# Three-layer network of attention, state-space, expert and recurrent blocks on 256 tokens

A Trainium2 kernel in raw Bass, and a series of changes to it. Each change is traced through the code, then its result is given.

The kernel projects 256 tokens through weight tiles that DMA streams into a four-slot `ring`, and PE, ACT and DVE each run their own queue over shared SBUF tensors such as `AUX`, `CONV` and `PROJ`. Small matmul results pass through PSUM banks 4 to 7 as numbered `JOBS`: job n uses bank 4 + n % 4, PE raises `job_made{n % 4}`, and the engine that empties the bank raises `job_taken{n % 4}`. `open_bank` makes PE wait until every earlier job of that bank has been taken. In the state-space part, for 32 heads in 16 pairs, PE makes a row of running sums (`cr`), DVE's `segment` subtracts `cum` into a slice of `SEG`, ACT takes the Exp, DVE's `weigh` multiplies by `CB`, and PE uses the slice in the `y` matmuls, which `gate_out` empties. `decay_ready` and `ssd_w` count heads between those engines.

## The inputs

The reference program's inputs, by name, type and shape:

~~~text
x: float32 [1, 256, 1024]
c: float32 [1, 1024]
w_ada: float32 [1, 1024, 6144]
b_ada: float32 [1, 6144]
w_in: float32 [1, 1024, 10272]
conv_w: float32 [1, 4, 3072]
conv_b: float32 [1, 3072]
dt_bias: float32 [1, 32]
a_log: float32 [1, 32]
d_skip: float32 [1, 32]
ssd_norm_w: float32 [1, 2048]
lambda_q1: float32 [1, 64]
lambda_k1: float32 [1, 64]
lambda_q2: float32 [1, 64]
lambda_k2: float32 [1, 64]
da_subln_w: float32 [1, 128]
w_attn_branch: float32 [1, 1024, 1024]
w_ssd_branch: float32 [1, 2048, 1024]
w_out: float32 [1, 1024, 1024]
ln1_g: float32 [1, 1024]
ln1_b: float32 [1, 1024]
peer_w_query: float32 [1, 1024, 2048]
peer_sub_keys: float32 [1, 2, 128, 128]
peer_u: float32 [1, 16384, 1024]
peer_v: float32 [1, 16384, 1024]
ln2_g: float32 [1, 1024]
ln2_b: float32 [1, 1024]
norm_mix_g_2: float32 [2, 1024]
norm_mlp_g_2: float32 [2, 1024]
final_norm_g_2: float32 [1024]
rec_w_in_2: float32 [1, 1024, 2048]
rec_conv_w_2: float32 [1, 4, 1024]
rec_conv_b_2: float32 [1, 1024]
rec_w_a_2: float32 [1, 4, 256, 256]
rec_b_a_2: float32 [1, 1024]
rec_w_x_2: float32 [1, 4, 256, 256]
rec_b_x_2: float32 [1, 1024]
rec_lambda_2: float32 [1, 1024]
rec_w_out_2: float32 [1, 1024, 1024]
att_w_in_2: float32 [1, 1024, 1736]
att_kv_norm_g_2: float32 [1, 128]
att_w_uk_2: float32 [1, 16, 64, 128]
att_w_uv_2: float32 [1, 16, 128, 64]
att_w_o_2: float32 [1, 1024, 1024]
rel_bias_2: float32 [32, 16]
mlp_w_up_2: float32 [2, 1024, 4096]
mlp_w_down_2: float32 [2, 4096, 1024]
~~~

## The kernel

This version passes the check below. Parts that the changes do not touch are left out, as marked.

~~~python
import math
from contextlib import ExitStack
import concourse.bass as bass
import numpy as np
from concourse import mybir
F32 = mybir.dt.float32
U32 = mybir.dt.uint32
ALU = mybir.AluOpType
ACT = mybir.ActivationFunctionType
AX = mybir.AxisListType
P = 128
TOK = 256
TT = TOK // P
D = 1024
DC = D // P
COLS = 256
SLOTS = 4
TILE = DC * COLS
NEG = -3.0e38
FAR = 1.0e30
HEADS = 8
DA_SCALE = 64 ** -0.5
LAMBDA_INIT = 0.8 - 0.6 * math.exp(0.0)
SSD_HEADS = 32
GROUPS = 4
EPS = 1e-5
EPS_2 = 1e-6
ALPHA = 2.0 ** 0.25
TOPK = 16
EXPERTS = 128 * 128
RG_C = 8.0
H_ATT = 16
H_IDX = 8
ATT_SCALE = 64 ** -0.5
IDX_W_SCALE = (8 ** -0.5) * (64 ** -0.5)
KEEP = 64
BUCKETS = 32
WIDE = P + TOK
STREAM = [("q", 1, 4), ("k", 1, 4), ("v", 1, 4), ("xbc", 1, 12), ("z", 1, 8), ("g", 1, 8),
# ... lines 40 to 43 left out
def _number_tiles():
    tile, colt = 0, 0
    for name, groups, cols in STREAM:
        TILE0[name], COLT0[name] = tile, colt
        tile += groups * cols
        colt += 0 if name == "uk_uv" else cols
    return tile
N_TILES = _number_tiles()
PARAMS = [("b_ada", 48), ("conv_w", 96), ("conv_b", 24), ("ssd_norm_w", 16), ("d_skip", 16), ("subln", 1),
# ... lines 53 to 55 left out
ROWS = [("dt_bias", 32), ("a_log", 32), ("lambda_q1", 64), ("lambda_k1", 64), ("lambda_q2", 64), ("lambda_k2", 64)]
CONSTS = [("ident", P), ("ones", P), ("dist", WIDE), ("triu", TOK), ("iota", TOPK), ("flip", P)]
def offsets(table):
    at, out = 0, {}
    for name, n in table:
        out[name] = (at, at + n)
        at += n
    return out, at
def plan_jobs():
    jobs = ["mod_a"]
    jobs += [("s", 0, 0), ("s", 0, 1)]
    for h in range(HEADS):
        if h == 1:
            jobs.append("dt")
        if h == 4:
            jobs += ["mod_b", "cum0", "cum1"]
        jobs.append(("t", h))
        if h + 1 < HEADS:
            jobs += [("s", h + 1, 0), ("s", h + 1, 1)]
        jobs.append(("o", h))
    jobs += [("yn", h) for h in range(HEADS)]
    jobs += [("xs", i) for i in range(8)] + [("cb", g) for g in range(GROUPS)]
    jobs += [("cr", 0), ("cr", 1)]
    for pair in range(SSD_HEADS // 2):
        if pair + 1 < SSD_HEADS // 2:
            jobs += [("cr", 2 * pair + 2), ("cr", 2 * pair + 3)]
        jobs.append(("y", pair))
    jobs += [("gn", g) for g in range(GROUPS)]
    jobs += ["mean1", "var1"]
    jobs += [("h2", i) for i in range(4)]
    jobs += [("sc", c) for c in range(16)]
    jobs += ["mean2", "var2"]
    jobs += ["rms_mix0"] + [("rg", c) for c in range(8)] + ["rms_mlp0"]
    jobs += ["bv", "rms_mix1", "wi", "rms_c", "ctok"] + [("dot", h) for h in range(H_IDX)]
    jobs += [("ql", h) for h in range(H_ATT)]
    jobs += [("lg", 0), ("lg", 1)]
    for h in range(H_ATT):
        if h + 2 < H_ATT:
            jobs.append(("lg", h + 2))
        jobs += [("pt", h), ("ol", h)]
        if h % 2 == 1:
            jobs.append(("ot", h // 2))
    jobs += ["rms_mlp1", "rms_fin"]
    return {name: n for n, name in enumerate(jobs)}
JOBS = plan_jobs()
def beside_head(h):
    return [("xbc", t) for t in range(3 * h, 3 * h + 3)] if h < 4 else [("z", t) for t in range(2 * h - 8, 2 * h - 6)]
VALUES_BESIDE = [range(0), range(0), range(0), range(0), range(0, 2), range(2, 5), range(5, 8), range(8, 11)]
def program(nc, io):
    PO, NPAR = offsets(PARAMS)
    RO, NROW = offsets(ROWS)
    CO, NCON = offsets(CONSTS)
    ctx = ExitStack()
    with ctx:
        def sb(name, shape, dt=F32):
            return ctx.enter_context(nc.sbuf_tensor(name, shape, dt))
        sems = {}
        def S(name):
            if name not in sems:
                sems[name] = ctx.enter_context(nc.semaphore(name))
            return sems[name]
        ring = sb("ring", [P, SLOTS, TILE])
        X = sb("X", [P, DC, TOK])
        H = sb("H", [P, DC, TOK])
        PROJ = sb("PROJ", [P, 72, TOK])
        V = sb("V", [P, TT, D])
        CONV = sb("CONV", [P, 24, TOK])
        AUX = sb("AUX", [P, 32, TOK])
        SCR = sb("SCR", [P, 3840])
# ... lines 125 to 131 left out
        RS = AUX[:, 31, :]
        PS = ctx.enter_context(nc.psum_tensor("PS", [P, 8, 512], F32))
        def pc(name, i=0, n=1):
            a = PO[name][0] + i
            return par[:, a:a + n]
        def row(name):
            return rows[:, RO[name][0]:RO[name][1]]
        def cst(name, a=0, b=None):
            return con[:, CO[name][0] + a:CO[name][1] if b is None else CO[name][0] + b]
        ident, ones = cst("ident"), cst("ones")
        def flat(ap):
            return ap.rearrange("p a b -> p (a b)")
        def over(ap, n):
            return ap.rearrange("p (o k) -> p o k", o=1).broadcast_to([P, n, ap.shape[1]])
        def each(ap, n):
            return ap.rearrange("p a (b o) -> p a b o", o=1).broadcast_to([P, ap.shape[1], ap.shape[2], n])
        Q, K, Z, XBC, G = (PROJ[:, a:b, :] for a, b in ((0, 8), (8, 16), (16, 32), (32, 56), (56, 72)))
        YA, MIX, YS = PROJ[:, 0:8, :], PROJ[:, 8:16, :], PROJ[:, 32:48, :]
        SC = [[SCR[:, (2 * b + j) * WIDE:(2 * b + j + 1) * WIDE] for j in range(2)] for b in range(2)]
        AM = [SCR[:, (4 + b) * WIDE:(5 + b) * WIDE] for b in range(2)]
        AT = [SCR[:, (6 + b) * WIDE:(7 + b) * WIDE] for b in range(2)]
        AB = [SCR[:, (8 + b) * WIDE:(9 + b) * WIDE] for b in range(2)]
        adaW = AUX[:, :, :].rearrange("p (s k) n -> p s k n", s=SLOTS)
        adaE = PROJ[:, 8:40, :].rearrange("p (s k) n -> p s k n", s=SLOTS)
        def ada_done(i, s):
            return 4 * DC * i + 2 * DC * (s // 2) + 2 * (DC - 1) + s % 2 + 1
        XDT = flat(AUX[:, 0:16, :]).rearrange("p (t n) -> p t n", t=TT)
        CB = flat(AUX[:, 16:22, :]).rearrange("p (g n) -> p g n", g=GROUPS)
        SEG = flat(AUX[:, 22:28, :]).rearrange("p (b n) -> p b n", n=WIDE)
        dt_, dtA, cum, dtx, dty, dtz, arow = (dts[:, i] for i in range(7))
        def bank(job):
            return PS[:, 4 + JOBS[job] % 4, :]
        def wait_made(e, job):
            n = JOBS[job]
            e.wait_ge(S(f"job_made{n % 4}"), n // 4 + 1)
        def made(ins, job):
            ins.then_inc(S(f"job_made{JOBS[job] % 4}"), 1)
        def wait_taken(e, job):
            n = JOBS[job]
            e.wait_ge(S(f"job_taken{n % 4}"), n // 4 + 1)
        def taken(ins, job):
            ins.then_inc(S(f"job_taken{JOBS[job] % 4}"), 1)
        def open_bank(e, job):
            n = JOBS[job]
            if n >= 4:
                e.wait_ge(S(f"job_taken{n % 4}"), n // 4)
            return PS[:, 4 + n % 4, :]
        def colt(name, t):
            return COLT0[name] + t
        def acc(n, c):
            return PS[:, n % 2, c * TOK:(c + 1) * TOK]
        def wait_column(e, name, t, groups=1):
            last = TILE0[name] + t * groups + groups - 1
            e.wait_ge(S(f"tile_used{last % SLOTS}"), last // SLOTS + 1)
        def evacuated(ins, name, t):
            ins.then_inc(S(f"pair_taken{colt(name, t) % 2}"), 1)
        def wait_evacuated(e, name, t):
            n = colt(name, t)
            e.wait_ge(S(f"pair_taken{n % 2}"), 2 * (n // 2 + 1))
# ... lines 191 to 194 left out
            def __init__(self, eng, name):
                self.eng, self.sem, self.n = eng, S(name), 0
            def did(self, ins):
                ins.then_inc(self.sem, 1)
                self.n += 1
            def settle(self):
                self.eng.wait_ge(self.sem, self.n)
        UV = [flat(AUX[:, 8 * i:8 * i + 8, :]) for i in range(4)] + \
             [flat(CONV[:, 8 * i:8 * i + 8, :]) for i in range(3)] + [flat(V[:, :, :])]
        NB = len(UV)
        SPT = HEADS * TOPK
        SLOTS_ALL = TT * SPT
        ND = 4
        H2T = flat(PROJ[:, 0:8, :]).rearrange("p (t n) -> p t n", t=TT)
        QT = PROJ[:, 16:32, :]
        SCO = flat(PROJ[:, 32:48, :]).rearrange("p (t c n) -> p t c n", t=TT, c=16)
        CAND = flat(PROJ[:, 48:64, :]).rearrange("p (t n) -> p t n", t=TT)
        HOT = flat(PROJ[:, 64:66, :]).rearrange("p (j a b) -> p j a b", j=2, a=TOPK)
        TV = SCR[:, 0:512].rearrange("p (t c k) -> p t c k", t=TT, c=16)
        TI = SCR[:, 512:1024].bitcast(U32).rearrange("p (t c k) -> p t c k", t=TT, c=16)
        TIF = SCR[:, 1024:1536].rearrange("p (t c k) -> p t c k", t=TT, c=16)
        TS = SCR[:, 1536:1792].rearrange("p (t h k) -> p t h k", t=TT, h=HEADS)
        TP = SCR[:, 1792:2048].bitcast(U32).rearrange("p (t h k) -> p t h k", t=TT, h=HEADS)
        RANK = SCR[:, 2048:2080].bitcast(U32).rearrange("p (j k) -> p j k", j=2)
        RANKF = SCR[:, 2304:2336].rearrange("p (j k) -> p j k", j=2)
        KEYS = SCR[:, 2816:2848].rearrange("p (j k) -> p j k", j=2)
        EIDX = SCR[:, 3328:3584].bitcast(U32).rearrange("p (t n) -> p t n", t=TT)
        GT = SCR[:, 3584:3840].rearrange("p (t h k) -> p t h k", t=TT, h=HEADS)
        GS_ = small[:, 128:144]
        EPS_COL, EPS2_COL = small[:, 225:226], small[:, 226:227]
        H_GAIN, H_SHIFT, X_GAIN, X_SHIFT = (small[:, a:a + 8] for a in (96, 104, 112, 120))
        DOT = small[:, 176:192]
        GEL = small[:, 192:208]
        W16 = small[:, 208:224]
        PRODS = [flat(PROJ[:, 8 + 4 * i:12 + 4 * i, :]) for i in range(2)]
        DIAG = [PROJ[:, 66 + i // 2, P * (i % 2):P * (i % 2) + P] for i in range(ND)]
        gflat = GT.rearrange("p t h k -> p t (h k)")
        def slot_done(e, n):
            e.wait_ge(S(f"uv_used{n % NB}"), n // NB + 1)
        def y_chunk(t, c):
            return PS[:, (2 if t == 0 else 0) + c // 4, P * (c % 4):P * (c % 4) + P]
        GATE, XR, XCV, RR, II, AA, T1, YR = (PROJ[:, 8 * i:8 * i + 8, :] for i in range(8))
        RGW = flat(CONV[:, 0:16, :]).rearrange("p (g n i m) -> p g n i m", g=2, n=8, i=2)
        HID = PROJ[:, 0:32, :]
        RL = [PROJ[:, 32 + i, :] for i in range(8)]
        SQ2 = PROJ[:, 64:72, :]
        BIAS = flat(CONV[:, :, :]).rearrange("p (h n) -> p h n", h=H_ATT)
        QT2, QI, KI, CR, CN = PROJ[:, 0:8, :], PROJ[:, 8:12, :], PROJ[:, 12, :], PROJ[:, 13, :], PROJ[:, 14, :]
        CTOK = PROJ[:, 15, :].rearrange("p (t c) -> p t c", t=TT)
        QLAT = PROJ[:, 16:32, :]
        w8 = flat(PROJ[:, 32:56, :]).rearrange("p (n k) -> p n k", k=WIDE)
        SCW, TMP, TMP2, MSK = w8[:, 0, :], w8[:, 1, :], w8[:, 2, :], w8[:, 3, :]
        PR = [w8[:, 4 + i, :] for i in range(4)]
        PT = [w8[:, 8 + i, :] for i in range(2)]
        OL = [w8[:, 10 + i, 0:TOK] for i in range(4)]
        OT = PROJ[:, 56:64, :]
        WI = small[:, 0:16].rearrange("p (t h) -> p t h", t=TT)
        BVS = AUX[0:16, 0:2, :].rearrange("p a b -> p (a b)")
        WWI = flat(AUX[:, 2:4, :])[:, 0:64].rearrange("p (k h) -> p k h", k=DC)
        SELH = flat(AUX[:, 4:6, :])[0:BUCKETS, 0:WIDE]
        RELB = flat(AUX[:, 6:8, :])[0:BUCKETS, 0:H_ATT]
        SK = PROJ[:, 70, :].rearrange("p (j k) -> p j k", j=2)
        RGC = small[:, 16:32]
        MX, SM = small[:, 32:64], small[:, 64:96]
        def SQA(h):
            return PROJ[:, 8 + h, :]
        ukuv = ring[:, (TILE0["uk_uv"]) % SLOTS, :]
        UK = ukuv[:, 0:1024].rearrange("p (g c) -> p g c", g=8)
        UVV = ukuv[:, 1024:2048].rearrange("p (h v) -> p h v", h=H_ATT)
# ... lines 264 to 266 left out
            def load(i, s):
                sp.dma_start(ring[:, s, :], io["stream"][SLOTS * i + s]).then_inc(S(f"tile_landed{s}"), 16)
# ... lines 269 to 283 left out
        def _(pe):
            def tile_wait(name, i):
                t = TILE0[name] + i
                pe.wait_ge(S(f"tile_landed{t % SLOTS}"), 16 * (t // SLOTS + 1))
                return ring[:, t % SLOTS, :].rearrange("p (k n) -> p k n", k=DC)
            def tile_done(ins, name, i):
                ins.then_inc(S(f"tile_used{(TILE0[name] + i) % SLOTS}"), 1)
            def project(name, t, src, groups=1, ready=None):
                n = colt(name, t)
                if n >= 2:
                    pe.wait_ge(S(f"pair_taken{n % 2}"), 2 * (n // 2))
                for g in range(groups):
                    w = tile_wait(name, t * groups + g)
                    for c in range(2):
                        for k in range(DC):
                            if ready and c == 0:
                                ready(g * DC + k)
                            mm = pe.matmul(acc(n, c), w[:, k, c * P:(c + 1) * P], src[:, g * DC + k, :],
                                           start=(g == 0 and k == 0 and (c == 0 or groups == 1)),
                                           stop=(g == groups - 1 and k == DC - 1), skip_group_check=groups > 1)
                    tile_done(mm, name, t * groups + g)
            def h_from(i):
                return lambda k: pe.wait_ge(S("h_ready"), i * DC + k + 1)
            def taken_from(name):
                def ready(k):
                    n = colt(name, k // 2)
                    pe.wait_ge(S(f"pair_taken{n % 2}"), 2 * (n // 2) + k % 2 + 1)
                return ready
            def sum_chunks(job, src, n, width=TOK, ready=None):
                o = open_bank(pe, job)
                for k in range(n):
                    if ready:
                        ready(k)
                    mm = pe.matmul(o[:, 0:width], ones, src[:, k, :], start=(k == 0), stop=(k == n - 1))
                made(mm, job)
# ... lines 319 to 338 left out
            def scores(h):
                for j in range(2):
                    o = open_bank(pe, ("s", h, j))
                    q, k = Q[64 * j:64 * j + 64, h, :], K[64 * j:64 * j + 64, h, :]
                    pe.matmul(o[:, 0:P], q[:, 0:P], k[:, 0:P], start=True, stop=True)
                    mm = pe.matmul(o[:, P:WIDE], q[:, P:TOK], k[:, :], start=True, stop=True)
                    made(mm, ("s", h, j))
            def attend_transpose(h):
                o = open_bank(pe, ("t", h))
                pe.wait_ge(S("da_diff"), h + 1)
                a = AM[h % 2]
                pe.transpose(o[:, 0:P], a[:, 0:P], ident)
                pe.transpose(o[:, P:2 * P], a[:, P:2 * P], ident)
                made(pe.transpose(o[:, 2 * P:3 * P], a[:, 2 * P:3 * P], ident), ("t", h))
            def attend(h):
                o = open_bank(pe, ("o", h))
                wait_taken(pe, ("t", h))
                at = AT[h % 2]
                pe.matmul(o[:, 0:TOK], V[:, 0, h * P:(h + 1) * P], at[:, 0:TOK], start=True, stop=False)
                made(pe.matmul(o[:, P:TOK], V[:, 1, h * P:(h + 1) * P], at[:, TOK:WIDE], start=False, stop=True), ("o", h))
# ... lines 359 to 406 left out
            for g in range(GROUPS):
                o = open_bank(pe, ("cb", g))
                b, c = CONV[:, 16 + g, :], CONV[:, 20 + g, :]
                pe.matmul(o[:, 0:TOK], b[:, 0:P], c, start=True, stop=True)
                made(pe.matmul(o[:, TOK:WIDE], b[:, P:TOK], c[:, P:TOK], start=True, stop=True), ("cb", g))
            def cum_row(h):
                o = open_bank(pe, ("cr", h))
                pe.matmul(o[:, 0:TOK], dtA[:, 0, h:h + 1].broadcast_to([P, P]), cst("triu"), start=True, stop=False)
                made(pe.matmul(o[:, P:TOK], dtA[:, 1, h:h + 1].broadcast_to([P, P]), cst("triu", 0, P),
                               start=False, stop=True), ("cr", h))
            cum_row(0)
            cum_row(1)
            project("g", 2, H)
            for pair in range(SSD_HEADS // 2):
                if pair in (2, 4, 6, 8, 10):
                    project("g", 2 + pair // 2, H)
                if pair + 1 < SSD_HEADS // 2:
                    cum_row(2 * pair + 2)
                    cum_row(2 * pair + 3)
                o = open_bank(pe, ("y", pair))
                if pair == 0:
                    for i in (4, 5, 6, 7):
                        wait_taken(pe, ("xs", i))
                for e in range(2):
                    h = 2 * pair + e
                    pe.wait_ge(S("ssd_w"), h + 1)
                    w = SEG[:, h % 4, :]
                    y = o[64 * e:64 * e + 64, :]
                    pe.matmul(y[:, 0:TOK], XDT[:, 0, 64 * h:64 * h + 64], w[:, 0:TOK], start=True, stop=False)
                    mm = pe.matmul(y[:, P:TOK], XDT[:, 1, 64 * h:64 * h + 64], w[:, TOK:WIDE], start=False, stop=True)
                made(mm, ("y", pair))
            pe.wait_ge(S("ya_ready"), 1)
            for t in range(4):
                project("attn", t, YA)
            for g in range(GROUPS):
                pe.wait_ge(S("ys_square"), 4 * (g + 1))
# ... lines 443 to 459 left out
            def weigh_value(n):
                t, k, b = n // SPT, n % SPT, n % NB
                pe.wait_ge(S("diag_ready"), n + 1)
                for c in range(DC):
                    mm = pe.matmul(y_chunk(t, c), UV[b][:, D + c * P:D + (c + 1) * P], DIAG[n % ND],
                                   start=(k == 0 and c % 4 == 0), stop=(k == SPT - 1), skip_group_check=True)
                mm.then_inc(S(f"uv_used{b}"), 1)
            for t in range(8):
# ... lines 468 to 484 left out
            def rms(job, k):
                sum_chunks(job, SQ2, DC, ready=lambda c: pe.wait_ge(S("rms_square"), DC * (k - 1) + c + 1))
# ... lines 487 to 644 left out
        def _(act):
            st = Steps(act, "act_step")
            def on(*a, **k):
                st.did(act.activation(*a, **k))
            act.dma_start(rows[:, :], io["rows"]).then_inc(S("rows_landed"), 16)
            for s in range(SLOTS):
                act.dma_start(flat(adaW[:, s]), io["ada"][s]).then_inc(S(f"ada_landed{s}"), 16)
            for s in range(SLOTS):
                act.dma_start(flat(adaE[:, s]), io["ada"][SLOTS + s]).then_inc(S(f"ada_early{s}"), 16)
            act.dma_start(wdt[:, :, :], io["wdt"]).then_inc(S("wdt_landed"), 16)
            act.wait_ge(S("params_landed"), 32)
            act.activation(small[:, 240:248], pc("c", 0, 8), ACT.Silu).then_inc(S("c_ready"), 1)
            def ada_load(i):
                for s in range(SLOTS):
                    act.wait_ge(S("ada_tiles"), ada_done(i - 1 if i > 2 else 0, s))
                    act.dma_start(flat(adaW[:, s]), io["ada"][4 * i + s]).then_inc(S(f"ada_landed{s}"), 16)
            ada_load(2)
            act.wait_ge(S("h_ready"), DC)
            act.activation(X[:, :, :], X[:, :, :], ACT.Copy, scale=ALPHA).then_inc(S("x_scaled"), 1)
            act.wait_ge(S("lam_dots"), 2)
            act.activation(small[:, 18:20], small[:, 16:18], ACT.Exp).then_inc(S("lam_exp"), 1)
            def copy_out(name, t, dst):
                n = colt(name, t)
                wait_column(act, name, t)
                for c in range(2):
                    evacuated(act.activation(dst(c), acc(n, c), ACT.Copy), name, t)
# ... lines 671 to 676 left out
            def da_exp(h):
                act.wait_ge(S("da_negmax"), h + 1)
                for j in range(2):
                    for t in range(TT):
                        k = 2 * j + t
                        s = SC[h % 2][j][:, 0:P] if t == 0 else SC[h % 2][j][:, P:WIDE]
                        act.activation(s, s, ACT.Exp, bias=small[:, 8 * (h % 2) + k:8 * (h % 2) + k + 1],
                                       accum_out=small[:, 8 * (h % 2) + 4 + k:8 * (h % 2) + 5 + k]).then_inc(S("da_exp"), 1)
            dest = {"xbc": XBC, "z": Z, "g": G}
            def g_out(t):
                copy_out("g", t, lambda c: G[:, 2 * t + c, :])
            for h in range(HEADS):
# ... lines 689 to 693 left out
                wait_made(act, ("t", h))
                taken(act.activation(AT[h % 2], bank(("t", h))[:, 0:WIDE], ACT.Copy), ("t", h))
                wait_made(act, ("o", h))
                taken(act.activation(YA[:, h, :], bank(("o", h))[:, 0:TOK], ACT.Copy), ("o", h))
                if h == 2:
                    act.wait_ge(S("rows_landed"), 16)
                    on(arow[:, 0, :], row("a_log"), ACT.Exp)
                    act.wait_ge(S("dt_negabs"), 1)
                    on(flat(dty), flat(dtx), ACT.Exp)
                    st.settle()
                    act.activation(flat(dtz), flat(dty), ACT.Ln, bias=1.0).then_inc(S("dt_ln"), 1)
            for h in range(HEADS):
                if h == 0:
                    wait_taken(act, ("o", 7))
                    wait_taken(act, ("o", 6))
                    g_out(0)
                act.activation(SQA(h), YA[:, h, :], ACT.Square).then_inc(S("da_square"), 1)
            for c in range(24):
                act.wait_ge(S("conv_sum"), c + 1)
                act.activation(CONV[:, c, :], CONV[:, c, :], ACT.Silu).then_inc(S("conv_ready"), 1)
            g_out(1)
            act.activation(Z[:, :, :], Z[:, :, :], ACT.Silu).then_inc(S("z_ready"), 1)
            act.wait_ge(S("da_var"), 1)
            act.activation(MIX[:, :, :], MIX[:, :, :], ACT.Sqrt).then_inc(S("da_rstd"), 1)
            g_out(2)
            for h in range(SSD_HEADS):
                if h % 4 == 0 and 4 <= h <= 20:
                    g_out(2 + h // 4)
                wait_taken(act, ("cr", h))
                act.activation(SEG[:, h % 4, :], SEG[:, h % 4, :], ACT.Exp).then_inc(S("decay_ready"), 1)
            for c in range(0, 16, 8):
                act.activation(G[:, c:c + 8, :], G[:, c:c + 8, :], ACT.Sigmoid).then_inc(S("g_ready"), 1)
            for c in range(16):
                act.wait_ge(S("ys_gated"), c + 1)
                act.activation(CONV[:, c, :], YS[:, c, :], ACT.Square).then_inc(S("ys_square"), 1)
            act.wait_ge(S("eps_set"), 1)
            for g in range(GROUPS):
                wait_made(act, ("gn", g))
                taken(act.activation(AUX[:, 28 + g, :], bank(("gn", g))[:, 0:TOK], ACT.Sqrt, scale=1.0 / 512, bias=EPS_COL), ("gn", g))
            def norm_help(k):
                for c in range(DC):
# ... lines 735 to 739 left out
                wait_made(act, f"var{k}")
                taken(act.activation(RS[:, :], bank(f"var{k}")[:, 0:TOK], ACT.Sqrt, scale=1.0 / D, bias=EPS_COL), f"var{k}")
            norm_help(1)
            act.dma_start(PROJ[:, 70, :], io["sk"]).then_inc(S("sk_landed"), 16)
            for c in range(DC):
                act.wait_ge(S("h_ready"), DC + c + 1)
                act.activation(X[:, c, :], X[:, c, :], ACT.Identity, scale=X_GAIN[:, c:c + 1], bias=X_SHIFT[:, c:c + 1])\
                    .then_inc(S("x_scaled"), 1)
            def score_out(t):
                for c in (2 * t, 2 * t + 1):
                    wait_made(act, ("sc", c))
                    taken(act.activation(SCO[:, :, c, :], bank(("sc", c))[:, 0:TOK].rearrange("p (t n) -> p t n", t=TT),
                                         ACT.Copy), ("sc", c))
            def gate_exp(j):
                t, h = j // HEADS, j % HEADS
                act.wait_ge(S("top_shifted"), j + 1)
                act.activation(GT[:, t, h, :], GT[:, t, h, :], ACT.Exp, accum_out=GS_[:, j:j + 1]).then_inc(S("top_exp"), 1)
            def gelu(n):
                act.wait_ge(S("dot_ready"), n + 1)
                act.activation(GEL[:, n % 16:n % 16 + 1], DOT[:, n % 16:n % 16 + 1], ACT.Gelu).then_inc(S("gelu_ready"), 1)
            def weight(n):
                t, k, col = n // SPT, n % SPT, n % 16
                act.wait_ge(S("gates_ready"), n // TOPK + 1)
                act.wait_ge(S("gelu_ready"), n + 1)
                act.activation(W16[:, col:col + 1], GEL[:, col:col + 1], ACT.Copy, scale=gflat[:, t, k:k + 1])\
                    .then_inc(S("weight_ready"), 1)
                if n >= ND:
                    slot_done(act, n - ND)
                act.wait_ge(S("weight_ready"), n + 1)
                act.activation(DIAG[n % ND], ident, ACT.Copy, scale=W16[:, col:col + 1]).then_inc(S("diag_ready"), 1)
            for t in range(8):
                copy_out("query", t, lambda c: QT[:, 2 * t + c, :])
                if t == 0:
                    for i in range(4):
                        wait_made(act, ("h2", i))
                        taken(act.activation(H2T[:, i // 2, 512 * (i % 2):512 * (i % 2) + 512], bank(("h2", i)), ACT.Copy),
                              ("h2", i))
                if t:
                    score_out(t - 1)
                if t == 2:
                    gate_exp(0)
                    gate_exp(1)
                for n in VALUES_BESIDE[min(t + 1, 7)] if t < 7 else ():
                    gelu(n)
                    weight(n)
            score_out(7)
            for n in range(VALUES_BESIDE[7][-1] + 1, SLOTS_ALL):
                gelu(n)
                weight(n)
                if n % TOPK == TOPK - 1 and n // TOPK + 2 < TT * HEADS:
                    gate_exp(n // TOPK + 2)
            for b in range(NB):
                act.wait_ge(S(f"uv_used{b}"), SLOTS_ALL // NB)
            act.dma_start(flat(CONV[:, 0:16, :]), io["rgw"]).then_inc(S("rgw_landed"), 16)
            act.dma_start(WWI[:, :, :], io["wwi"]).then_inc(S("bias_consts_landed"), 16)
            act.dma_start(SELH, io["selh"]).then_inc(S("bias_consts_landed"), 16)
            act.dma_start(RELB, io["relb"]).then_inc(S("bias_consts_landed"), 16)
            norm_help(2)
            def rms_help(job, last=None):
# ... lines 799 to 805 left out
                wait_made(act, job)
                taken(act.activation(RS[:, :], bank(job)[:, 0:TOK], ACT.Sqrt, scale=1.0 / D, bias=EPS2_COL), job)
            act.wait_ge(S("lam_negabs"), 1)
            on(RGC[:, 8:16], RGC[:, 0:8], ACT.Exp)
            st.settle()
            act.activation(RGC[:, 0:8], RGC[:, 8:16], ACT.Ln, bias=1.0).then_inc(S("lam_ln"), 1)
            rms_help("rms_mix0")
            def rec_gate_out(t):
                n = colt("rec_in", t)
                wait_column(act, "rec_in", t)
                for c in range(2):
                    evacuated(act.activation(GATE[:, 2 * (t - 4) + c, :], acc(n, c), ACT.Gelu_apprx_tanh), "rec_in", t)
            def sigmoids(c0):
                for c in range(c0, c0 + 4):
                    wait_made(act, ("rg", c))
                    b = bank(("rg", c))
                    on(RR[:, c, :], b[:, 0:TOK], ACT.Sigmoid, bias=pc("rec_b_a", c))
                    taken(act.activation(II[:, c, :], b[:, TOK:2 * TOK], ACT.Sigmoid, bias=pc("rec_b_x", c)), ("rg", c))
# ... lines 824 to 834 left out
            for c in (0, 4):
                act.wait_ge(S("u_square"), c // 4 + 1)
                act.activation(T1[:, c:c + 4, :], T1[:, c:c + 4, :], ACT.Sqrt, scale=-1.0).then_inc(S("u_root"), 1)
            rec_gate_out(7)
            rms_help("rms_mlp0", "rec_out")
# ... lines 840 to 860 left out
            def att_q_out(t):
                copy_out("att_in", t, lambda c: QT2[:, 2 * (t - 3) + c, :])
# ... lines 863 to 877 left out
            def att_exp(h):
                act.wait_ge(S("lg_negmax"), h + 1)
                for t in range(TT):
                    p = PR[h % 4][:, 0:P] if t == 0 else PR[h % 4][:, P:WIDE]
                    k = 2 * (h % 4) + t
                    act.activation(p, p, ACT.Exp, bias=MX[:, k:k + 1], accum_out=SM[:, k:k + 1]).then_inc(S("lg_exp"), 1)
            att_exp(0)
            for h in range(H_ATT):
# ... lines 886 to 898 left out
        def _(dve):
# ... lines 900 to 938 left out
            def da_scores(h):
                dve.wait_ge(S("da_bias"), h + 1)
                m = small[:, 8 * (h % 2):8 * (h % 2) + 4]
                for j in range(2):
# ... lines 943 to 946 left out
                    for t, (x, y) in enumerate(((0, P), (P, WIDE))):
                        ins = dve.tensor_tensor_reduce(SC[h % 2][j][:, x:y], b[:, x:y], AB[h % 2][:, x:y], DA_SCALE, NEG,
                                                       ALU.add, ALU.max, m[:, 2 * j + t:2 * j + t + 1])
                        if t:
                            taken(ins, ("s", h, j))
                        else:
                            did(ins)
# ... lines 954 to 990 left out
            for h in range(HEADS):
                da_scores(h)
                if h == 0:
                    dve.wait_ge(S("lam_exp"), 1)
                    did(dve.scalar_tensor_tensor(small[:, 20:21], small[:, 19:20], -LAMBDA_INIT, small[:, 18:19],
                                                 ALU.add, ALU.subtract))
                    settle()
                if h == 1:
                    dve.wait_ge(S("rows_landed"), 16)
                    wait_made(dve, "dt")
                    taken(dve.tensor_tensor(dt_[:, :, :], bank("dt")[:, 0:64].rearrange("p (t n) -> p t n", t=TT),
                                            over(row("dt_bias"), TT), ALU.add), "dt")
                    wait_taken(dve, "dt")
                    dve.scalar_tensor_tensor(flat(dtx), flat(dt_), -1.0, flat(dt_), ALU.mult, ALU.min).then_inc(S("dt_negabs"), 1)
                if h < 4:
                    ada(2 + h, 4 * h)
                da_combine(h)
                if h == 3:
                    dve.wait_ge(S("dt_ln"), 1)
                    did(dve.scalar_tensor_tensor(flat(dt_), flat(dt_), 0.0, flat(dtz), ALU.max, ALU.add))
                    settle()
                    dve.scalar_tensor_tensor(dtA[:, :, :], dt_[:, :, :], -1.0, over(arow[:, 0, :], TT), ALU.mult, ALU.mult)\
                        .then_inc(S("dta_ready"), 1)
                if h == 4:
                    wait_made(dve, "mod_b")
                    taken(dve.tensor_tensor(mod[:, 16:48], bank("mod_b")[:, 0:32], pc("b_ada", 16, 32), ALU.add), "mod_b")
                    wait_taken(dve, "mod_b")
                    did(dve.tensor_scalar(mod[:, 32:40], mod[:, 32:40], 1.0, None, ALU.add))
                    settle()
                    g, b = pc("ln1_g", 0, DC), pc("ln1_b", 0, DC)
                    did(dve.tensor_tensor(H_GAIN, g, mod[:, 32:40], ALU.mult))
                    did(dve.tensor_tensor(H_SHIFT, b, mod[:, 32:40], ALU.mult))
                    did(dve.tensor_scalar(X_GAIN, g, ALPHA, None, ALU.mult))
                    did(dve.tensor_scalar(X_SHIFT, b, ALPHA, None, ALU.mult))
                    settle()
                    did(dve.tensor_tensor(H_SHIFT, H_SHIFT, mod[:, 24:32], ALU.add))
                    for t in range(TT):
                        wait_made(dve, f"cum{t}")
                        taken(dve.tensor_copy(cum[:, t, :], bank(f"cum{t}")[:, 0:32]), f"cum{t}")
                        wait_taken(dve, f"cum{t}")
                if 4 <= h < 7:
                    for t in range(4 * (h - 4), 4 * (h - 4) + 4):
                        wait_evacuated(dve, "xbc", t)
                    conv(8 * (h - 4), 8, XBC, "conv_w", "conv_b", 24, CONV, "conv_sum")
            for h in range(HEADS):
                wait_made(dve, ("yn", h))
                taken(dve.tensor_scalar(MIX[:, h, :], bank(("yn", h))[:, 0:TOK], 1.0 / P, EPS, ALU.mult, ALU.add), ("yn", h))
            for h in range(4, 8):
                wait_taken(dve, ("yn", h))
            dve.reciprocal(MIX[:, :, :], MIX[:, :, :]).then_inc(S("da_var"), 1)
            did(dve.tensor_scalar(small[:, 21:22], pc("subln"), 1.0 - LAMBDA_INIT, None, ALU.mult))
            for i in range(8):
                wait_made(dve, ("xs", i))
                t, q = i % 2, i // 2
                taken(dve.tensor_tensor(XDT[:, t, 512 * q:512 * q + 512].rearrange("p (h n) -> p h n", n=64),
                                        bank(("xs", i)).rearrange("p (h n) -> p h n", n=64),
                                        dt_[:, t, 8 * q:8 * q + 8].rearrange("p (h o) -> p h o", o=1).broadcast_to([P, 8, 64]),
                                        ALU.mult), ("xs", i))
            for g in range(GROUPS):
                wait_made(dve, ("cb", g))
                b = bank(("cb", g))
                did(dve.tensor_tensor(CB[:, g, 0:TOK], b[:, 0:TOK], cst("triu"), ALU.mult))
                taken(dve.tensor_tensor(CB[:, g, TOK:WIDE], b[:, TOK:WIDE], cst("triu", 0, P), ALU.mult), ("cb", g))
            settle()
            for g in range(GROUPS):
                wait_taken(dve, ("cb", g))
            dve.wait_ge(S("da_rstd"), 1)
            dve.scalar_tensor_tensor(YA[:, :, :], YA[:, :, :], small[:, 21:22], MIX[:, :, :], ALU.mult, ALU.mult)\
                .then_inc(S("ya_ready"), 1)
            def segment(h):
                wait_made(dve, ("cr", h))
                b = bank(("cr", h))
                if h >= 4:
                    wait_made(dve, ("y", (h - 4) // 2))
                did(dve.tensor_scalar(SEG[:, h % 4, 0:TOK], b[:, 0:TOK], cum[:, 0, h:h + 1], 0.0, ALU.subtract, ALU.min))
                taken(dve.tensor_scalar(SEG[:, h % 4, TOK:WIDE], b[:, P:TOK], cum[:, 1, h:h + 1], 0.0,
                                        ALU.subtract, ALU.min), ("cr", h))
            def weigh(h):
                dve.wait_ge(S("decay_ready"), h + 1)
                dve.tensor_tensor(SEG[:, h % 4, :], SEG[:, h % 4, :], CB[:, h // 8, :], ALU.mult).then_inc(S("ssd_w"), 1)
            def gate_out(pair):
                wait_made(dve, ("y", pair))
                taken(dve.scalar_tensor_tensor(YS[:, pair, :], CONV[:, pair, :], pc("d_skip", pair), bank(("y", pair))[:, 0:TOK],
                                               ALU.mult, ALU.add), ("y", pair))
                wait_taken(dve, ("y", pair))
                if pair == 0:
                    dve.wait_ge(S("z_ready"), 1)
                dve.tensor_tensor(YS[:, pair, :], YS[:, pair, :], Z[:, pair, :], ALU.mult).then_inc(S("ys_gated"), 1)
            segment(0)
            segment(1)
            for pair in range(SSD_HEADS // 2):
                if pair >= 1:
                    gate_out(pair - 1)
                if pair + 1 < SSD_HEADS // 2:
                    segment(2 * pair + 2)
                weigh(2 * pair)
                if pair + 1 < SSD_HEADS // 2:
                    segment(2 * pair + 3)
                weigh(2 * pair + 1)
            gate_out(SSD_HEADS // 2 - 1)
            dve.wait_ge(S("g_ready"), 2)
            for t in range(4):
                n = colt("attn", t)
                wait_column(dve, "attn", t)
                for c in range(2):
                    k = 2 * t + c
                    evacuated(dve.tensor_tensor(MIX[:, k, :], acc(n, c), G[:, k, :], ALU.mult), "attn", t)
            for g in range(GROUPS):
                wait_taken(dve, ("gn", g))
                did(dve.reciprocal(AUX[:, 28 + g, :], AUX[:, 28 + g, :]))
                settle()
                for k in range(4 * g, 4 * g + 4):
                    dve.scalar_tensor_tensor(YS[:, k, :], YS[:, k, :], pc("ssd_norm_w", k), AUX[:, 28 + g, :], ALU.mult, ALU.mult)\
                        .then_inc(S("ys_ready"), 1)
                dve.wait_ge(S("ys_ready"), 4 * (g + 1))
# ... lines 1106 to 1123 left out
            def center(i):
                wait_made(dve, f"mean{i}")
                for c in range(DC):
                    ins = dve.scalar_tensor_tensor(H[:, c, :], bank(f"mean{i}")[:, 0:TOK], -1.0 / D, X[:, c, :], ALU.mult, ALU.add)
                    if c < DC - 1:
                        ins.then_inc(S("centered"), 1)
                    else:
                        taken(ins, f"mean{i}")
                wait_taken(dve, f"mean{i}")
                wait_taken(dve, f"var{i}")
                did(dve.reciprocal(RS[:, :], RS[:, :]))
                settle()
# ... lines 1136 to 1157 left out
            def pick_keys(j):
                t, h = j // HEADS, j % HEADS
                cs = (2 * h, 2 * h + 1)
                for c in cs:
                    wait_taken(dve, ("sc", c))
                top16([SCO[:, t, c, :] for c in cs], [TV[:, t, c, :] for c in cs], [TI[:, t, c, :] for c in cs])
                did(dve.tensor_copy(TIF[:, t, 2 * h:2 * h + 2, :], TI[:, t, 2 * h:2 * h + 2, :]))
            def pick_pairs(j):
# ... lines 1166 to 1171 left out
                top16([cand], [TS[:, t, h, :]], [TP[:, t, h, :]])
                dve.tensor_scalar(GT[:, t, h, :], TS[:, t, h, :], TS[:, t, h, 0:1], None, ALU.subtract)\
                    .then_inc(S("top_shifted"), 1)
            def pick_experts(j):
# ... lines 1176 to 1193 left out
            def gates(j):
                t, h = j // HEADS, j % HEADS
                dve.wait_ge(S("top_exp"), j + 1)
                did(dve.reciprocal(GS_[:, j:j + 1], GS_[:, j:j + 1]))
                settle()
                dve.tensor_scalar(GT[:, t, h, :], GT[:, t, h, :], GS_[:, j:j + 1], None, ALU.mult).then_inc(S("gates_ready"), 1)
            def dot(n):
                b = n % NB
                dve.wait_ge(S(f"uv_landed{b}"), 16 * (n // NB + 1))
                if n >= 2:
                    dve.wait_ge(S("dot_ready"), n - 1)
                dve.tensor_tensor_reduce(PRODS[n % 2], UV[b][:, 0:D], H2T[:, n // SPT, :], 1.0, 0.0, ALU.mult, ALU.add,
                                         DOT[:, n % 16:n % 16 + 1]).then_inc(S("dot_ready"), 1)
            def add_ffn(t):
                slot_done(dve, (t + 1) * SPT - 1)
                for c in range(DC):
                    x = X[:, c, t * P:(t + 1) * P]
                    dve.scalar_tensor_tensor(x, y_chunk(t, c), mod[:, 40 + c:41 + c], x, ALU.mult, ALU.add)\
                        .then_inc(S("y_added"), 1)
# ... lines 1213 to 1247 left out
            def rms_norm(job, g, g0, out_sem="h_ready"):
                wait_taken(dve, job)
                did(dve.reciprocal(RS[:, :], RS[:, :]))
                settle()
                for c in range(DC):
                    dve.scalar_tensor_tensor(H[:, c, :], X[:, c, :], pc(g, g0 + c), RS[:, :], ALU.mult, ALU.mult)\
                        .then_inc(S(out_sem), 1)
            dve.scalar_tensor_tensor(RGC[:, 0:8], pc("rec_lambda", 0, 8), -1.0, pc("rec_lambda", 0, 8), ALU.mult, ALU.min).then_inc(S("lam_negabs"), 1)
            did(dve.tensor_scalar(small[:, 232:240], pc("rec_lambda", 0, 8), 0.0, None, ALU.min))
            dve.wait_ge(S("lam_ln"), 1)
# ... lines 1258 to 1391 left out
def lay_out(np_, inputs):
    a = {k: np_.asarray(v) for k, v in inputs.items()}
    def tiles(w):
        i, o = w.shape
        return w.reshape(i // D, DC, P, o // COLS, COLS).transpose(3, 0, 2, 1, 4).reshape(-1, P, TILE)
    def cols(v):
        return v.reshape(-1, P).T
# ... lines 1399 to 1412 left out
    def dist(q0, n):
        d = (q0 + p_[:, None] - np_.arange(n)[None, :]).astype(f)
        return np_.where(d >= 0, d, f(FAR)).astype(f)
    con = np_.concatenate([np_.eye(P, dtype=f), np_.ones((P, P), f), dist(0, P), dist(P, TOK),
                           (p_[:, None] <= m_[None, :]).astype(f), np_.tile(np_.arange(TOPK, dtype=f), (P, 1)),
# ... lines 1418 to 1427 left out
    return {
# ... lines 1429 to 1431 left out
        "rows": np_.tile(rows, (P, 1)),
# ... lines 1433 to 1442 left out
def kernel(**inputs):
# ... lines 1444 to 1449 left out
    for name, a in lay_out(_np, inputs).items():
        a = _np.ascontiguousarray(a)
        arrays[f"in_{name}_dram"] = a
        io[name] = nc.dram_tensor(f"in_{name}_dram", a.shape, _mybir.dt.from_np(a.dtype), kind="ExternalInput").ap()
    io["bv"] = nc.dram_tensor("bias_by_distance", (H_ATT, WIDE), F32, kind="Internal").ap()
    io["outT"] = nc.dram_tensor("out_0_dram", (P, DC, TOK), F32, kind="ExternalOutput").ap()
# ... lines 1456 to 1460 left out
~~~

## The check

Each version is built for the chip and then run in the instruction-level simulator with its race detector on. The run must end, and the outputs must be finite and agree with the reference within bounds. A version can fail by a data race (a PSUM bank conflict among them), a semaphore race, a deadlock, NaN or inf, wrong values, a read of memory that it has not written, or a refusal by the build. The simulator fills memory that was never written with NaN and refuses most reads of bytes that still belong to an earlier tile.

## Change 1, to the kernel above

~~~diff
--- before.py
+++ after.py
@@ -1026,8 +1026,7 @@
                     did(dve.tensor_tensor(H_SHIFT, H_SHIFT, mod[:, 24:32], ALU.add))
                     for t in range(TT):
                         wait_made(dve, f"cum{t}")
-                        taken(dve.tensor_copy(cum[:, t, :], bank(f"cum{t}")[:, 0:32]), f"cum{t}")
-                        wait_taken(dve, f"cum{t}")
+                        taken(dve.tensor_scalar(cum[:, t, :], bank(f"cum{t}")[:, 0:32], -1.0, None, ALU.mult), f"cum{t}")
                 if 4 <= h < 7:
                     for t in range(4 * (h - 4), 4 * (h - 4) + 4):
                         wait_evacuated(dve, "xbc", t)
~~~

DVE now fills `cum` from each `cum{t}` bank with a multiply by -1.0 in place of a copy, and no longer waits on its own `taken` for that job. Two things are to be checked: whether every reader of `cum`, `segment` included, expects the sign now stored, and whether a later DVE wait covers the `cum` writes before `segment` reads them.

In the kernel above `cum[:, t, :]` holds the bank's value c, and `segment` forms b - c with `ALU.subtract`, clips it with `ALU.min` at 0.0, and leaves it to an Exp with no scale. Both b and c are running sums of `dtA`, which is negative: `dt_` is a maximum with 0.0 plus a logarithm, and it is multiplied by -1.0 and by an exponential. At a row's own token b equals c, so the weight is exp(0) = 1.

The change stores -c, and `segment` still subtracts. It now forms b + c. At the row's own token that is 2c, below zero, so the weight falls under 1, and every other allowed column shrinks too.

The dropped wait does no harm. `cum0` and `cum1` are jobs 21 and 22, the sixth increments of `job_taken1` and `job_taken2`; before `segment(0)` DVE waits for jobs 41 and 42, `("yn", 4)` and `("yn", 5)`, which ask those semaphores for 11. The wrong weights go through `weigh` into the `y` matmuls and `YS`.

Verdict: it gives wrong values.

Result: the version gave wrong values.

~~~text
output 0 (1, 256, 1024): relative error 4.857e-01 (under 2e-2 is asked for); farthest at (0, 178, 247): -0.3246680498123169 for -9.717690467834473
~~~

## Change 2, to the kernel above

~~~diff
--- before.py
+++ after.py
@@ -75,10 +75,10 @@
         jobs.append(("o", h))
     jobs += [("yn", h) for h in range(HEADS)]
     jobs += [("xs", i) for i in range(8)] + [("cb", g) for g in range(GROUPS)]
-    jobs += [("cr", 0), ("cr", 1)]
+    jobs += [("cr", h) for h in range(4)]
     for pair in range(SSD_HEADS // 2):
-        if pair + 1 < SSD_HEADS // 2:
-            jobs += [("cr", 2 * pair + 2), ("cr", 2 * pair + 3)]
+        if pair + 2 < SSD_HEADS // 2:
+            jobs += [("cr", 2 * pair + 4), ("cr", 2 * pair + 5)]
         jobs.append(("y", pair))
     jobs += [("gn", g) for g in range(GROUPS)]
     jobs += ["mean1", "var1"]
@@ -153,11 +153,12 @@
         AB = [SCR[:, (8 + b) * WIDE:(9 + b) * WIDE] for b in range(2)]
         adaW = AUX[:, :, :].rearrange("p (s k) n -> p s k n", s=SLOTS)
         adaE = PROJ[:, 8:40, :].rearrange("p (s k) n -> p s k n", s=SLOTS)
+        NSEG = 6
         def ada_done(i, s):
             return 4 * DC * i + 2 * DC * (s // 2) + 2 * (DC - 1) + s % 2 + 1
         XDT = flat(AUX[:, 0:16, :]).rearrange("p (t n) -> p t n", t=TT)
         CB = flat(AUX[:, 16:22, :]).rearrange("p (g n) -> p g n", g=GROUPS)
-        SEG = flat(AUX[:, 22:28, :]).rearrange("p (b n) -> p b n", n=WIDE)
+        SEG = flat(AUX[:, 22:31, :]).rearrange("p (b n) -> p b n", n=WIDE)
         dt_, dtA, cum, dtx, dty, dtz, arow = (dts[:, i] for i in range(7))
         def bank(job):
             return PS[:, 4 + JOBS[job] % 4, :]
@@ -430,7 +431,7 @@
                 for e in range(2):
                     h = 2 * pair + e
                     pe.wait_ge(S("ssd_w"), h + 1)
-                    w = SEG[:, h % 4, :]
+                    w = SEG[:, h % NSEG, :]
                     y = o[64 * e:64 * e + 64, :]
                     pe.matmul(y[:, 0:TOK], XDT[:, 0, 64 * h:64 * h + 64], w[:, 0:TOK], start=True, stop=False)
                     mm = pe.matmul(y[:, P:TOK], XDT[:, 1, 64 * h:64 * h + 64], w[:, TOK:WIDE], start=False, stop=True)
@@ -715,12 +716,27 @@
             act.activation(Z[:, :, :], Z[:, :, :], ACT.Silu).then_inc(S("z_ready"), 1)
             act.wait_ge(S("da_var"), 1)
             act.activation(MIX[:, :, :], MIX[:, :, :], ACT.Sqrt).then_inc(S("da_rstd"), 1)
+            def segment(h):
+                wait_made(act, ("cr", h))
+                if h >= NSEG:
+                    wait_made(act, ("y", (h - NSEG) // 2))
+                b = bank(("cr", h))
+                on(SEG[:, h % NSEG, 0:TOK], b[:, 0:TOK], ACT.Relu, scale=-1.0, bias=cum[:, 0, h:h + 1])
+                taken(act.activation(SEG[:, h % NSEG, TOK:WIDE], b[:, P:TOK], ACT.Relu, scale=-1.0, bias=cum[:, 1, h:h + 1]),
+                      ("cr", h))
+            def decay(h):
+                wait_taken(act, ("cr", h))
+                act.activation(SEG[:, h % NSEG, :], SEG[:, h % NSEG, :], ACT.Exp, scale=-1.0).then_inc(S("decay_ready"), 1)
             g_out(2)
+            for t in range(TT):
+                wait_taken(act, f"cum{t}")
             for h in range(SSD_HEADS):
-                if h % 4 == 0 and 4 <= h <= 20:
-                    g_out(2 + h // 4)
-                wait_taken(act, ("cr", h))
-                act.activation(SEG[:, h % 4, :], SEG[:, h % 4, :], ACT.Exp).then_inc(S("decay_ready"), 1)
+                if h % 4 == 0 and 8 <= h <= 24:
+                    g_out(1 + h // 4)
+                segment(h)
+                if h:
+                    decay(h - 1)
+            decay(SSD_HEADS - 1)
             for c in range(0, 16, 8):
                 act.activation(G[:, c:c + 8, :], G[:, c:c + 8, :], ACT.Sigmoid).then_inc(S("g_ready"), 1)
             for c in range(16):
@@ -1057,17 +1073,9 @@
             dve.wait_ge(S("da_rstd"), 1)
             dve.scalar_tensor_tensor(YA[:, :, :], YA[:, :, :], small[:, 21:22], MIX[:, :, :], ALU.mult, ALU.mult)\
                 .then_inc(S("ya_ready"), 1)
-            def segment(h):
-                wait_made(dve, ("cr", h))
-                b = bank(("cr", h))
-                if h >= 4:
-                    wait_made(dve, ("y", (h - 4) // 2))
-                did(dve.tensor_scalar(SEG[:, h % 4, 0:TOK], b[:, 0:TOK], cum[:, 0, h:h + 1], 0.0, ALU.subtract, ALU.min))
-                taken(dve.tensor_scalar(SEG[:, h % 4, TOK:WIDE], b[:, P:TOK], cum[:, 1, h:h + 1], 0.0,
-                                        ALU.subtract, ALU.min), ("cr", h))
             def weigh(h):
                 dve.wait_ge(S("decay_ready"), h + 1)
-                dve.tensor_tensor(SEG[:, h % 4, :], SEG[:, h % 4, :], CB[:, h // 8, :], ALU.mult).then_inc(S("ssd_w"), 1)
+                dve.tensor_tensor(SEG[:, h % NSEG, :], SEG[:, h % NSEG, :], CB[:, h // 8, :], ALU.mult).then_inc(S("ssd_w"), 1)
             def gate_out(pair):
                 wait_made(dve, ("y", pair))
                 taken(dve.scalar_tensor_tensor(YS[:, pair, :], CONV[:, pair, :], pc("d_skip", pair), bank(("y", pair))[:, 0:TOK],
@@ -1076,17 +1084,12 @@
                 if pair == 0:
                     dve.wait_ge(S("z_ready"), 1)
                 dve.tensor_tensor(YS[:, pair, :], YS[:, pair, :], Z[:, pair, :], ALU.mult).then_inc(S("ys_gated"), 1)
-            segment(0)
-            segment(1)
             for pair in range(SSD_HEADS // 2):
-                if pair >= 1:
-                    gate_out(pair - 1)
-                if pair + 1 < SSD_HEADS // 2:
-                    segment(2 * pair + 2)
                 weigh(2 * pair)
-                if pair + 1 < SSD_HEADS // 2:
-                    segment(2 * pair + 3)
                 weigh(2 * pair + 1)
+                if pair >= 2:
+                    gate_out(pair - 2)
+            gate_out(SSD_HEADS // 2 - 2)
             gate_out(SSD_HEADS // 2 - 1)
             dve.wait_ge(S("g_ready"), 2)
             for t in range(4):
~~~

`segment` moves from DVE to ACT as a negated Relu, `SEG` gets six slices, the `JOBS` order puts `cr` two pairs ahead, and `gate_out` runs two pairs late. Two things are to be checked: whether PE's unchanged `cum_row` and `y` order matches `JOBS` within each bank without deadlock, and whether ACT's `SEG` writes are ordered after `cum` is written and earlier readers of those slices finish.

PE's pair p, from pair 1, issues `cr` 2p+2, `cr` 2p+3 and `y` p, now jobs 58+3p, 59+3p and 63+3p. `y` p shares a bank with `cr` 2p+3, issued just before it; the last two, 103 and 104, follow `y` 12 and `cr` 30. Each bank thus still sees ascending jobs. From pair 3 `cr` 2p+2 needs `gate_out(p-3)`, in DVE's round p-1 behind `weigh(2p-1)`; that needs `decay(2p-1)`, issued after `segment(2p)`, whose row PE made in pair p-1. `y` p needs `segment(2p+3)` and `weigh(2p+1)`, which rest on rows issued before it. `g_out(1 + h // 4)` at head h needs the column of PE's pair h/2-2, issued ahead of that pair's rows. No circle forms.

ACT waits for `cum0` and `cum1`, jobs 21 and 22, asking 6 of `job_taken1` and `job_taken2`, before any `segment`. Six slices of 384 fill `AUX` rows 22 to 30 exactly. Rows 28 to 30, new to `SEG`, serve `adaW` before, for `ada` calls that DVE issues ahead of the `cum` takes, and the `gn` Sqrt after, behind all of `ys_gated`. `segment(h)` for h >= 6 waits for `y` (h-6)//2, the last reader of head h-6, which itself waited for `ssd_w`. Every user has `h % NSEG`. Relu gives max(cum - b, 0), and the Exp's -1.0 restores exp(min(b - cum, 0)).

Verdict: it passes the check.

Result: the version passed the check.

## Change 3, on top of change 2

~~~diff
--- before.py
+++ after.py
@@ -415,15 +415,15 @@
                 pe.matmul(o[:, 0:TOK], dtA[:, 0, h:h + 1].broadcast_to([P, P]), cst("triu"), start=True, stop=False)
                 made(pe.matmul(o[:, P:TOK], dtA[:, 1, h:h + 1].broadcast_to([P, P]), cst("triu", 0, P),
                                start=False, stop=True), ("cr", h))
-            cum_row(0)
-            cum_row(1)
+            for h in range(4):
+                cum_row(h)
             project("g", 2, H)
             for pair in range(SSD_HEADS // 2):
+                if pair + 2 < SSD_HEADS // 2:
+                    cum_row(2 * pair + 4)
+                    cum_row(2 * pair + 5)
                 if pair in (2, 4, 6, 8, 10):
                     project("g", 2 + pair // 2, H)
-                if pair + 1 < SSD_HEADS // 2:
-                    cum_row(2 * pair + 2)
-                    cum_row(2 * pair + 3)
                 o = open_bank(pe, ("y", pair))
                 if pair == 0:
                     for i in (4, 5, 6, 7):
@@ -431,7 +431,7 @@
                 for e in range(2):
                     h = 2 * pair + e
                     pe.wait_ge(S("ssd_w"), h + 1)
-                    w = SEG[:, h % NSEG, :]
+                    w = SEG[:, h % 4, :]
                     y = o[64 * e:64 * e + 64, :]
                     pe.matmul(y[:, 0:TOK], XDT[:, 0, 64 * h:64 * h + 64], w[:, 0:TOK], start=True, stop=False)
                     mm = pe.matmul(y[:, P:TOK], XDT[:, 1, 64 * h:64 * h + 64], w[:, TOK:WIDE], start=False, stop=True)
~~~

PE issues `cum_row` two pairs ahead, before `project`, and its `y` matmuls take their weights from `SEG[:, h % 4, :]`. Two things are to be checked: whether the slice PE reads for each head is the one `segment`, `decay` and `weigh` filled, and whether the new `cum_row` order lets each `open_bank` wait be met while `gate_out` runs two pairs late.

`segment`, `decay` and `weigh` place head h in `SEG[:, h % NSEG, :]`, NSEG being 6, while the `y` matmuls now read `SEG[:, h % 4, :]`. Heads 0 to 3 agree. Head 4, the first of `y` 2, was filled in slice 4, and PE reads slice 0, which belongs to heads 0, 6, 12 and so on.

For that read PE holds `ssd_w` >= 5, from `weigh(4)`, and through the opening of `cr` 8 (job 67, behind `y` 0, job 63) the `taken` of `gate_out(0)`. The next head written to slice 0 is 6. ACT's `segment(6)` waits for its own row and `y` 0 alone, and the rows for heads 6 and 7 come from PE's pair 1, so `decay(6)` needs nothing of `y` 2. DVE issues `weigh(6)` in round 3, behind `gate_out(0)`. Its write to slice 0 is unordered against PE's read, which also gets the wrong head.

The bank waits themselves hold: `cr` 2p+4 needs `gate_out(p-2)` in DVE's round p, behind `weigh(2p+1)`, and that rests on `segment(2p+2)`, whose row PE made in pair p-1.

Verdict: it fails with a data race.

Result: the version failed with a data race.

~~~text
RaceCondition: Single-core race (core 0)
READ(AUX) without proper synchronization with prior op WRITE(AUX) which is DVE instruction #474, but this READ is only synchronized with DVE instructions through #472.
Prior Instruction I-10679 : DVE TensorTensor wait:S[decay_ready]>=7 out=[dt.float32@AUX_set+5632:[[8192, 128], [1, 384]]] in=[dt.float32@AUX_set+5632:[[8192, 128], [1, 384]], dt.float32@AUX_set+4096:[[8192, 128], [1, 384]]] op=AluOpType.mult  update:S[ssd_w]++1
Current Instruction I-1089 :  PE Matmult wait:S[ssd_w]>=5 out=[dt.float32@PS_set+2560:[[4096, 64], [1, 256]]] in=[dt.float32@AUX_set+5632:[[8192, 128], [1, 256]], dt.float32@AUX_set+256:[[8192, 128], [1, 64]]] start_tensor_calc=True stop_tensor_calc=False tile_size=(128, 64) tile_position=(0, 0) 
~~~

## Change 4, on top of change 2

~~~diff
--- before.py
+++ after.py
@@ -415,15 +415,15 @@
                 pe.matmul(o[:, 0:TOK], dtA[:, 0, h:h + 1].broadcast_to([P, P]), cst("triu"), start=True, stop=False)
                 made(pe.matmul(o[:, P:TOK], dtA[:, 1, h:h + 1].broadcast_to([P, P]), cst("triu", 0, P),
                                start=False, stop=True), ("cr", h))
-            cum_row(0)
-            cum_row(1)
+            for h in range(4):
+                cum_row(h)
             project("g", 2, H)
             for pair in range(SSD_HEADS // 2):
+                if pair + 2 < SSD_HEADS // 2:
+                    cum_row(2 * pair + 4)
+                    cum_row(2 * pair + 5)
                 if pair in (2, 4, 6, 8, 10):
                     project("g", 2 + pair // 2, H)
-                if pair + 1 < SSD_HEADS // 2:
-                    cum_row(2 * pair + 2)
-                    cum_row(2 * pair + 3)
                 o = open_bank(pe, ("y", pair))
                 if pair == 0:
                     for i in (4, 5, 6, 7):
@@ -716,27 +716,12 @@
             act.activation(Z[:, :, :], Z[:, :, :], ACT.Silu).then_inc(S("z_ready"), 1)
             act.wait_ge(S("da_var"), 1)
             act.activation(MIX[:, :, :], MIX[:, :, :], ACT.Sqrt).then_inc(S("da_rstd"), 1)
-            def segment(h):
-                wait_made(act, ("cr", h))
-                if h >= NSEG:
-                    wait_made(act, ("y", (h - NSEG) // 2))
-                b = bank(("cr", h))
-                on(SEG[:, h % NSEG, 0:TOK], b[:, 0:TOK], ACT.Relu, scale=-1.0, bias=cum[:, 0, h:h + 1])
-                taken(act.activation(SEG[:, h % NSEG, TOK:WIDE], b[:, P:TOK], ACT.Relu, scale=-1.0, bias=cum[:, 1, h:h + 1]),
-                      ("cr", h))
-            def decay(h):
-                wait_taken(act, ("cr", h))
-                act.activation(SEG[:, h % NSEG, :], SEG[:, h % NSEG, :], ACT.Exp, scale=-1.0).then_inc(S("decay_ready"), 1)
             g_out(2)
-            for t in range(TT):
-                wait_taken(act, f"cum{t}")
             for h in range(SSD_HEADS):
                 if h % 4 == 0 and 8 <= h <= 24:
                     g_out(1 + h // 4)
-                segment(h)
-                if h:
-                    decay(h - 1)
-            decay(SSD_HEADS - 1)
+                wait_taken(act, ("cr", h))
+                act.activation(SEG[:, h % NSEG, :], SEG[:, h % NSEG, :], ACT.Exp).then_inc(S("decay_ready"), 1)
             for c in range(0, 16, 8):
                 act.activation(G[:, c:c + 8, :], G[:, c:c + 8, :], ACT.Sigmoid).then_inc(S("g_ready"), 1)
             for c in range(16):
@@ -1073,6 +1058,14 @@
             dve.wait_ge(S("da_rstd"), 1)
             dve.scalar_tensor_tensor(YA[:, :, :], YA[:, :, :], small[:, 21:22], MIX[:, :, :], ALU.mult, ALU.mult)\
                 .then_inc(S("ya_ready"), 1)
+            def segment(h):
+                wait_made(dve, ("cr", h))
+                b = bank(("cr", h))
+                if h >= NSEG:
+                    wait_made(dve, ("y", (h - NSEG) // 2))
+                did(dve.tensor_scalar(SEG[:, h % NSEG, 0:TOK], b[:, 0:TOK], cum[:, 0, h:h + 1], 0.0, ALU.subtract, ALU.min))
+                taken(dve.tensor_scalar(SEG[:, h % NSEG, TOK:WIDE], b[:, P:TOK], cum[:, 1, h:h + 1], 0.0,
+                                        ALU.subtract, ALU.min), ("cr", h))
             def weigh(h):
                 dve.wait_ge(S("decay_ready"), h + 1)
                 dve.tensor_tensor(SEG[:, h % NSEG, :], SEG[:, h % NSEG, :], CB[:, h // 8, :], ALU.mult).then_inc(S("ssd_w"), 1)
@@ -1084,12 +1077,16 @@
                 if pair == 0:
                     dve.wait_ge(S("z_ready"), 1)
                 dve.tensor_tensor(YS[:, pair, :], YS[:, pair, :], Z[:, pair, :], ALU.mult).then_inc(S("ys_gated"), 1)
+            for h in range(4):
+                segment(h)
             for pair in range(SSD_HEADS // 2):
                 weigh(2 * pair)
                 weigh(2 * pair + 1)
-                if pair >= 2:
-                    gate_out(pair - 2)
-            gate_out(SSD_HEADS // 2 - 2)
+                if pair + 2 < SSD_HEADS // 2:
+                    segment(2 * pair + 4)
+                    segment(2 * pair + 5)
+                if pair >= 1:
+                    gate_out(pair - 1)
             gate_out(SSD_HEADS // 2 - 1)
             dve.wait_ge(S("g_ready"), 2)
             for t in range(4):
~~~

`segment` returns to DVE as subtract and min, the Exp loses its negative scale, PE issues `cum_row` two pairs ahead, and `gate_out` runs one pair late. Two things are to be checked: whether the PE, ACT and DVE orders let every `open_bank`, `g_out` and `segment` wait be met, and whether all users of `SEG` agree on slice and sign for each head.

PE issues in `JOBS` order: pair p, up to 13, has jobs 61+3p, 62+3p and 63+3p, which from pair 2 wait for `y` p-2, `cr` 2p+2 and `cr` 2p+3 to be taken (`y` 14 and `y` 15, jobs 103 and 104, wait for `y` 12 and `cr` 30). DVE's round p-1 does all three, in `segment(2p+2)`, `segment(2p+3)` and `gate_out(p-2)`, from rows PE made by pair p-1. In round p `segment(2p+4)` needs that pair's first row and `y` p-1; `y` p-1 needs `weigh(2p-1)`, already issued. ACT's `g_out(1 + h // 4)` at head h needs the column of pair h/2-2, while Exp h is first needed by `y` h/2. That column in turn needs a `g_out` from two columns back, at head h-8 or before the loop. Every wait points backwards.

`segment`, the Exp, `weigh` and the `y` matmuls all use `h % NSEG`. `segment` stores min(b - cum, 0), and the Exp has no scale, so the signs agree. `segment(h)` for h >= 6 waits for `y` (h-6)//2, which contains head h-6, the slice's last user. `decay_ready` >= h + 1 and `ssd_w` >= h + 1 then pass each slice from ACT to DVE to PE. DVE had waited for its own `cum` writes.

Verdict: it passes the check.

Result: the version passed the check.

## Change 5, on top of change 4

~~~diff
--- before.py
+++ after.py
@@ -415,15 +415,15 @@
                 pe.matmul(o[:, 0:TOK], dtA[:, 0, h:h + 1].broadcast_to([P, P]), cst("triu"), start=True, stop=False)
                 made(pe.matmul(o[:, P:TOK], dtA[:, 1, h:h + 1].broadcast_to([P, P]), cst("triu", 0, P),
                                start=False, stop=True), ("cr", h))
-            for h in range(4):
-                cum_row(h)
+            cum_row(0)
+            cum_row(1)
             project("g", 2, H)
             for pair in range(SSD_HEADS // 2):
-                if pair + 2 < SSD_HEADS // 2:
-                    cum_row(2 * pair + 4)
-                    cum_row(2 * pair + 5)
                 if pair in (2, 4, 6, 8, 10):
                     project("g", 2 + pair // 2, H)
+                if pair + 1 < SSD_HEADS // 2:
+                    cum_row(2 * pair + 2)
+                    cum_row(2 * pair + 3)
                 o = open_bank(pe, ("y", pair))
                 if pair == 0:
                     for i in (4, 5, 6, 7):
~~~

PE goes back to issuing `cum_row` one pair ahead, after `project`, while `JOBS` and the DVE `segment` calls stay two pairs ahead. Two things are to be checked: whether jobs sharing a bank are still issued in `JOBS` order, so `job_made` counts name the right job, and whether DVE's `segment` waits can be met without PE first needing a later `weigh` or `gate_out`.

From pair 1 PE issues jobs 58+3p, 59+3p and 63+3p: `cr` 2p+2, `cr` 2p+3 and `y` p. The bank of `y` p last held 59+3p, issued just before it, and, up to `y` 11, next holds 67+3p, a row of pair p+3. `y` 0, job 63, follows `cr` 2, job 59, in pair 0; the last two, 103 and 104, follow `y` 12 and `cr` 30. Every bank sees its jobs ascending, so the counts in `wait_made` and `wait_taken` name the right job.

DVE first runs `segment(0)` to `segment(3)`; PE issues rows 2 and 3 before `y` 0 asks for any `ssd_w`. In round p DVE's `segment(2p+4)` needs a row from PE's pair p+1, behind `y` p. `y` p needs `weigh(2p+1)`, issued earlier in round p, and `cr` 2p+3 taken, done in round p-1. That row also needs `y` p-2 taken, by `gate_out(p-2)` in round p-1, and its partner needs `cr` 2p+2 taken, in the same round. `segment`'s own wait is on `y` p-1, before `y` p. No wait leads to a later `weigh` or `gate_out`.

Verdict: it passes the check.

Result: the version passed the check.
